# Two transformer layers mixing a gated linear recurrence and sparse attention

A Trainium2 kernel in Tile, and a series of changes to it. Each change is traced through the code, then its result is given.

The kernel runs `DEPTH` = 2 layers over 512 tokens, and each layer combines four gated-recurrence heads (`hg_*`), eight attention heads (`nsa_*`, `cmp_*`), an output projection, a gated FFN and two norms. Projections run on TensorE as three products of high and low float32r parts (`mm3`) into PSUM, which ScalarE and VectorE evacuate. Relative-position biases are made once in `setup`: a one-hot matmul fills `rv` in DRAM, from which `strip` (through `Z`) and `cstrip` (through `csd`) load the bias tiles. SBUF and PSUM tiles share slots by tag, for example 11 slots for tag `a`, and the framework tracks each tile's accesses and places the semaphore waits. `nsa_all` weaves other projections between attention steps through `hooks`.

## The inputs

The reference program's inputs, by name, type and shape:

~~~text
x: float32 [1, 512, 1024]
w_in: float32 [2, 1024, 3352]
hg_lb_param: float32 [2, 512]
hg_norm_w: float32 [2, 128]
cmp_pos_k: float32 [2, 32, 64]
cmp_w1_k: float32 [2, 2048, 128]
cmp_w2_k: float32 [2, 128, 64]
cmp_pos_v: float32 [2, 32, 64]
cmp_w1_v: float32 [2, 2048, 128]
cmp_w2_v: float32 [2, 128, 64]
rel_bias: float32 [32, 8]
w_out: float32 [2, 1024, 1024]
ln1_g: float32 [2, 1024]
ln1_b: float32 [2, 1024]
w_ffn_gate: float32 [2, 1024, 2816]
w_ffn_up: float32 [2, 1024, 2816]
w_ffn_down: float32 [2, 2816, 1024]
ln2_g: float32 [2, 1024]
ln2_b: float32 [2, 1024]
~~~

## The kernel

This version passes the check below.

~~~python
import math
from contextlib import ExitStack
import numpy as np
import concourse.bass as bass
import concourse.tile as tile
from concourse import mybir
from concourse._compat import with_exitstack
F32 = mybir.dt.float32
F32R = mybir.dt.float32r
U8 = mybir.dt.uint8
AF = mybir.ActivationFunctionType
OP = mybir.AluOpType
AX = mybir.AxisListType.X
D, S, DEPTH, DFF = 1024, 512, 2, 2816
NK, NT, NF = D // 128, S // 128, DFF // 128
ALPHA = (2.0 * DEPTH) ** 0.25
NEG = 1e30
NZ = 640
RVL = NZ + 16 * 63
COLS = dict(hq=0, hf=512, hi=1024, hg=1536, nq=2048, kc=2560, vc=2688, ks=2816, vs=2944, kw=3072, vw=3200, gt=3328)
FEAT = ["hf0", "hq0", "hf1", "hq1", "hf2", "hq2", "hf3", "hq3", "ks0", "kw0", "kc0", "vc0", "nq0", "nq1", "nq2", "nq3"]
GELU_C = math.sqrt(2.0 / math.pi)
def ap_of(t, offset, dims):
    return bass.AP(tensor=t.tensor, offset=t.offset + offset, ap=dims)
class Kern:
    def __init__(self, tc, io):
        self.tc, self.nc, self.io = tc, tc.nc, io
    def small(self, w, name, dt=F32, tag="n"):
        return self.sb.tile([128, w], dt, name=name, tag="sm" + tag, bufs=dict(n=8, h=4, l=6, s=4)[tag])
    def m(self, shape, name, dt=F32, tag="n"):
        return self.sb.tile(shape, dt, name=name, tag="m" + tag, bufs=2)
    def ps(self, tag, shape=None):
        bufs = dict(d=2, s=2, t=2, h=1, o=1)[tag]
        return self.pp.tile(shape or [128, 512], F32, name="ps_" + tag, tag=tag, bufs=bufs)
    def big(self, name, dt=F32):
        return self.sb.tile([128, 4, 512], dt, name=name, tag="a", bufs=11)
    def load_w(self, src, w=1024, tag=None):
        nc = self.nc
        raw = self.sb.tile([128, 1024], F32, name="wraw", tag="wr", bufs=2)
        nc.sync.dma_start(raw[:, :w], src)
        if tag is None:
            hi = [self.sb.tile([128, 1024], F32R, name="whi", tag="wh", bufs=3)]
            lo = [self.sb.tile([128, 1024], F32R, name="wlo", tag="wl", bufs=3)]
            step = 1024
        else:
            hi, lo = ([self.sb.tile([128, 512], F32R, name="wx", tag=tag[0], bufs=tag[1]) for _ in range(2)] for _ in range(2))
            step = 512
        with self.tc.high_priority(offset=3000):
            for i in range(0, w, step):
                n = min(step, w - i)
                h, o = hi[i // step][:, :n], lo[i // step][:, :n]
                nc.scalar.copy(h, raw[:, i:i + n])
                nc.vector.tensor_tensor(o, raw[:, i:i + n], h.bitcast(F32), op=OP.subtract)
        return lambda c, n: (hi[c // step][:, c % step:c % step + n], lo[c // step][:, c % step:c % step + n])
    def mm3(self, out, ah, al, bh, bl, start, stop):
        t = self.nc.tensor
        first = t.matmul(out, ah, bh, start=start, stop=False)
        t.matmul(out, ah, bl, start=False, stop=False)
        t.matmul(out, al, bh, start=False, stop=stop)
        return first
    def feat_mm(self, pt, w, x, n0=0, n1=S):
        XH, XL = x
        for k in range(NK):
            self.mm3(pt[:, n0:n1], *w(k * 128, 128), XH[k // 4][:, k % 4, n0:n1], XL[k // 4][:, k % 4, n0:n1], k == 0, k == NK - 1)
    def feats(self, srcs, x, consume, split):
        if not split:
            for i, s in enumerate(srcs):
                w = self.load_w(s)
                pt = self.ps("d")
                self.feat_mm(pt, w, x)
                consume(i, pt)
            return
        ws, pts = [], []
        for i, s in enumerate(srcs):
            ws.append(self.load_w(s, tag=None if i < 3 else ("at", 8)))
            pts.append(self.ps("ddsso"[i]))
        for n0 in (0, S // 2):
            for i in range(len(srcs)):
                self.feat_mm(pts[i], ws[i], x, n0, n0 + S // 2)
                if n0:
                    consume(i, pts[i])
    def tok_mm(self, pts, w, xs, ks, k0, k1, halves=((0, 1),)):
        for hs in halves:
            for i, k in enumerate(ks):
                for t in [2 * h + e for h in hs for e in range(2)]:
                    wh, wl = w(i * 256, 256)
                    m = self.mm3(pts[t // 2][:, (t % 2) * 256:(t % 2 + 1) * 256], *xs(k, t), wh, wl,
                                 k == k0 and t % 2 == 0, k == k1 and t % 2 == 1)
                    if k == k0:
                        if t % 2 == 0:
                            first = m
                        else:
                            self.tc.add_manual_dep(m.ins, first.ins.name, mybir.DependencyInfo(
                                mybir.DependencyClass.NoSync, mybir.DependencyReason.DATA), reason="bank start")
    def xs_of(self, x):
        XH, XL = x
        def f(k, t):
            s = slice(t * 128, (t + 1) * 128)
            return XH[k // 4][:, k % 4, s], XL[k // 4][:, k % 4, s]
        return f
    def setup(self):
        nc, io = self.nc, self.io
        x = ([self.big("xh", F32R) for _ in range(2)], [self.big("xl", F32R) for _ in range(2)])
        self.x = x
        for kq in range(2):
            raw = self.big("xraw")
            for k in range(4):
                nc.scalar.dma_start(raw[:, k], io["xT"][(4 * kq + k) * 128:(4 * kq + k + 1) * 128, :])
            for k in range(4):
                nc.scalar.copy(x[0][kq][:, k], raw[:, k])
                nc.vector.tensor_tensor(x[1][kq][:, k], raw[:, k], x[0][kq][:, k].bitcast(F32), op=OP.subtract)
        cp = self.cp
        self.ident = cp.tile([128, 128], F32, name="ident")
        nc.gpsimd.dma_start(self.ident, io["ident"])
        self.masks = cp.tile([128, 5, 128], U8, name="masks")
        mf = self.sb.tile([128, 1024], F32, name="wraw", tag="wr", bufs=2)
        nc.gpsimd.dma_start(mf[:, :640], io["masks"])
        nc.vector.tensor_copy(self.masks.rearrange("p a b -> p (a b)"), mf[:, :640])
        lbp = cp.tile([128, 2, 4], F32, name="lbp")
        nc.gpsimd.dma_start(lbp, io["lb"])
        rbx = cp.tile([33, 8], F32, name="rbx")
        nc.gpsimd.dma_start(rbx, io["rbx"])
        self.valid = cp.tile([128, 1], F32, name="valid")
        nc.gpsimd.dma_start(self.valid, io["valid"])
        self.mhalf = cp.tile([128, 4], F32, name="mhalf")
        nc.gpsimd.memset(self.mhalf, -0.5)
        mx = self.small(4, "lbm")
        nc.vector.tensor_tensor(mx, lbp[:, 0], lbp[:, 1], op=OP.max)
        e = cp.tile([128, 2, 4], F32, name="lbe")
        nc.vector.tensor_tensor(e, lbp, mx[:, None, :].to_broadcast([128, 2, 4]), op=OP.subtract)
        nc.scalar.activation(e, e, AF.Exp)
        sm = self.small(4, "lbs")
        nc.vector.tensor_tensor(sm, e[:, 0], e[:, 1], op=OP.add)
        nc.vector.reciprocal(sm, sm)
        nc.vector.tensor_tensor(e, e, sm[:, None, :].to_broadcast([128, 2, 4]), op=OP.mult)
        self.lb = cp.tile([128, 2, 4], F32, name="lbv")
        nc.vector.tensor_tensor(self.lb[:, 0], e[:, 0], e[:, 1], op=OP.add)
        nc.vector.tensor_tensor(self.lb[:, 0], self.lb[:, 0], e[:, 0], op=OP.subtract)
        nc.vector.tensor_scalar(self.lb[:, 1], self.lb[:, 0], -1.0, 1.0, op0=OP.mult, op1=OP.add)
        self.KC = [cp.tile([128, 2, 32], F32R, name="kch"), cp.tile([128, 2, 32], F32R, name="kcl")]
        for t in self.KC:
            nc.gpsimd.memset(t.bitcast(F32), 0.0)
        self.VZ = cp.tile([128, 4, 128], F32R, name="vz")
        nc.gpsimd.memset(self.VZ.bitcast(F32), 0.0)
        self.VC = [cp.tile([32, 128], F32R, name=f"vc{g}") for g in range(2)]
        self.rv = self.dr.tile([8, RVL], F32, name="rv")
        for c in range(0, RVL, 412):
            oh = self.m([33, 412], "oh")
            nc.gpsimd.dma_start(oh, io["oh"][:, c:c + 412])
            pt = self.ps("s")
            nc.tensor.matmul(pt[:8, :412], rbx, oh, start=True, stop=True)
            r = self.m([8, 412], "rvs")
            nc.vector.tensor_copy(r, pt[:8, :412])
            nc.gpsimd.dma_start(self.rv[:, c:c + 412], r)
        self.Z = self.dr.tile([8, 128 * (NZ + 1)], F32, name="Z")
        for h in range(8):
            nc.gpsimd.dma_start(ap_of(self.Z, h * self.Z.shape[1], [[NZ + 1, 128], [1, NZ]]),
                                ap_of(self.rv, h * RVL, [[0, 128], [1, NZ]]))
        self.csd = self.dr.tile([128, 448], F32, name="csd")
        for a in range(8):
            nc.gpsimd.dma_start(self.csd[16 * a:16 * a + 16].rearrange("p (h m) -> p h m", h=8),
                                ap_of(self.rv, NZ + 7 - a, [[63, 16], [RVL, 8], [1, 56]]))
    def strip(self, h):
        st = self.sb.tile([128, 512], F32, name="strip", tag="st", bufs=2)
        self.nc.gpsimd.dma_start(st, ap_of(self.Z, h * self.Z.shape[1] + 127, [[NZ, 128], [1, 512]]))
        return st
    def cstrip(self, g):
        cs = self.sb.tile([128, 512], F32, name="cstrip", tag="st", bufs=2)
        self.nc.gpsimd.dma_start(cs[:, :448], self.csd)
        c3 = cs[:, :448].rearrange("p (h m) -> p h m", h=8)
        return [c3[:, 4 * g:4 * g + 4, 8 * q:8 * q + 32] for q in range(4)]
    def hg_gate(self, l, h, pt):
        nc = self.nc
        F = self.sb.tile([128, 512], F32, name="hgF", tag="f", bufs=6)
        K = self.sb.tile([128, 512], F32, name="hgK", tag="f", bufs=6)
        with self.tc.high_priority(offset=1000):
            nc.scalar.activation(F, pt, AF.Sigmoid)
            nc.scalar.activation(K, pt, AF.Sigmoid, scale=-1.0)
        if l > 0:
            nc.vector.tensor_scalar(F, F, self.lb[:, 1, h:h + 1], self.lb[:, 0, h:h + 1], op0=OP.mult, op1=OP.add)
            nc.vector.tensor_scalar(K, K, self.lb[:, 1, h:h + 1], None, op0=OP.mult)
        self.F[h], self.K[h] = F, K
    def hg_q(self, h, pt):
        Q = self.sb.tile([128, 512], F32, name="hgQ", tag="f", bufs=6)
        with self.tc.high_priority(offset=1000):
            self.nc.scalar.copy(Q, pt)
        self.Q[h] = Q
    def hg_levels(self, h, tag):
        nc = self.nc
        F, K, Q = self.F[h], self.K[h], self.Q[h]
        dg = self.sb.tile([128, 4, 128], F32, name="atd", tag="at", bufs=8)
        a7 = self.sb.tile([128, 2, 128], F32, name="at7", tag="a7", bufs=4)
        a8 = self.sb.tile([128, 2, 256], F32, name="at8", tag="at", bufs=8)
        self.AT[h] = (dg, a7, a8)
        def blk(j):
            return slice(j * 128, (j + 1) * 128)
        for lev in range(-1, 9):
            p = self.ps(tag)
            if lev < 7:
                p4 = p.rearrange("p (j t) -> p j t", t=128)
                for j in range(4):
                    if lev < 0:
                        nc.tensor.matmul(p4[:, j], K[:, blk(j)], Q[:, blk(j)], start=True, stop=True)
                    else:
                        o, q = (a.rearrange("p (n two w) -> p n two w", two=2, w=1 << lev)[:, :, 1] for a in (p4[:, j], Q[:, blk(j)]))
                        nc.tensor.matmul(o, K[:, blk(j)], q, start=True, stop=True)
                if lev < 0:
                    nc.vector.tensor_tensor(dg, p4, self.ident[:, None, :].to_broadcast([128, 4, 128]), op=OP.mult)
                    nc.vector.tensor_tensor(Q, Q, F, op=OP.mult)
                elif lev < 5:
                    w = 1 << lev
                    n = 64 // w
                    nc.vector.copy_predicated(
                        dg.rearrange("p j (n two w) -> p j n two w", two=2, w=w)[:, :, :, 1],
                        self.masks[:, lev:lev + 1].rearrange("p j (n two w) -> p j n two w", two=2, w=w)[:, :, :, 1]
                        .to_broadcast([128, 4, n, w]),
                        p4.rearrange("p j (n two w) -> p j n two w", two=2, w=w)[:, :, :, 1])
                else:
                    w = 1 << lev
                    for s in range(0, 128, 2 * w):
                        nc.scalar.copy(dg[s:s + w, :, s + w:s + 2 * w], p4[s:s + w, :, s + w:s + 2 * w])
            elif lev == 7:
                for i in range(2):
                    nc.tensor.matmul(p[:, blk(i)], K[:, blk(2 * i)], Q[:, blk(2 * i + 1)], start=True, stop=True)
                nc.scalar.copy(a7.rearrange("p a b -> p (a b)"), p[:, :256])
            else:
                for i in range(2):
                    nc.tensor.matmul(p[:, i * 256:(i + 1) * 256], K[:, blk(i)], Q[:, 256:], start=True, stop=True)
                nc.scalar.copy(a8.rearrange("p a b -> p (a b)"), p)
            yield
            if 0 <= lev < 8:
                w = 1 << lev
                n = 512 // (2 * w)
                Fv, Kv, Qv = (t.rearrange("p (n two w) -> p n two w", two=2, w=w) for t in (F, K, Q))
                nc.vector.tensor_tensor(Qv[:, :, 1], Qv[:, :, 1], Fv[:, :, 0, 0:1].to_broadcast([128, n, w]), op=OP.mult)
                nc.vector.tensor_tensor(Kv[:, :, 0], Kv[:, :, 0], Fv[:, :, 1, 0:1].to_broadcast([128, n, w]), op=OP.mult)
                if lev < 7:
                    nc.vector.tensor_tensor(Fv[:, :, 0, 0], Fv[:, :, 0, 0], Fv[:, :, 1, 0], op=OP.mult)
    def hg_pair(self, h):
        a, b = self.hg_levels(h, "h"), self.hg_levels(h + 1, "t")
        for _ in range(11):
            next(a, None)
            next(b, None)
    def hg_out(self, h, gn):
        nc = self.nc
        dg, a7, a8 = self.AT[h]
        hs = slice(h * 128, (h + 1) * 128)
        V, G = self.V, self.G
        po = self.ps("h")
        p4 = po.rearrange("p (j t) -> p j t", t=128)
        terms = [[(dg[:, 0], 0)],
                 [(a7[:, 0], 0), (dg[:, 1], 1)],
                 [(a8[:, 0, :128], 0), (a8[:, 1, :128], 1), (dg[:, 2], 2)],
                 [(a8[:, 0, 128:], 0), (a8[:, 1, 128:], 1), (a7[:, 1], 2), (dg[:, 3], 3)]]
        for t in range(4):
            for i, (a, j) in enumerate(terms[t]):
                nc.tensor.matmul(p4[:, t], a, V[:, j, hs], start=i == 0, stop=i == len(terms[t]) - 1)
        ss = self.small(4, "ss", tag="h")
        y = self.m([128, 4, 128], "hy", tag="h")
        for t in range(4):
            nc.scalar.activation(y[:, t], p4[:, t], AF.Square, accum_out=ss[:, t:t + 1])
        nc.vector.tensor_scalar(ss, ss, 1.0 / 128, 1e-6, op0=OP.mult, op1=OP.add)
        rs = self.small(4, "rs", tag="h")
        nc.gpsimd.tensor_tensor(rs, ss, self.mhalf, op=OP.pow)
        for t in range(4):
            nc.vector.scalar_tensor_tensor(y[:, t], p4[:, t], rs[:, t:t + 1], G[:, t, hs], op0=OP.mult, op1=OP.mult)
        pt = self.ps("h")
        for t in range(4):
            nc.tensor.transpose(pt[:, t * 128:(t + 1) * 128], y[:, t], self.ident)
        yh, yl = self.yat(h)
        nc.scalar.activation(yh, pt, AF.Copy, scale=gn)
        nc.vector.scalar_tensor_tensor(yl, pt, gn, yh.bitcast(F32), op0=OP.mult, op1=OP.subtract)
    def dup_k(self, b, pt):
        nc = self.nc
        KH, KL = self.KHL
        with self.tc.high_priority(offset=1000):
            for g in range(2):
                src = pt[g * 64:(g + 1) * 64]
                a, o = g * 64, 64 - g * 64
                i = 2 * b + g
                nc.scalar.copy(KH[a:a + 64, i], src)
                nc.scalar.copy(KH[o:o + 64, i], src)
                nc.vector.tensor_tensor(KL[a:a + 64, i], src, KH[a:a + 64, i].bitcast(F32), op=OP.subtract)
                nc.scalar.copy(KL[o:o + 64, i], KL[a:a + 64, i].bitcast(F32))
    def take_q(self, u, pt):
        nc = self.nc
        for i in range(2):
            q = self.sb.tile([128, 512], F32R, name="qs", tag="qs", bufs=4)
            src = pt[i * 64:(i + 1) * 64]
            a, o = i * 64, 64 - i * 64
            with self.tc.high_priority(offset=1000):
                nc.scalar.activation(q[a:a + 64], src, AF.Copy, scale=-0.125)
                nc.vector.scalar_tensor_tensor(q[o:o + 64], src, -0.125, q[a:a + 64].bitcast(F32),
                                               op0=OP.mult, op1=OP.subtract)
            self.QS[2 * u + i] = q
    def take_vsg(self, t, pt):
        nc = self.nc
        p4 = pt[:, :256].rearrange("p (c d) -> p c d", d=64)
        o = self.VT[:, t].rearrange("p (c e) -> p c e", e=128)
        with self.tc.high_priority(offset=1000):
            nc.scalar.copy(o[:, :, :64], p4)
            nc.vector.tensor_tensor(o[:, :, 64:], p4, o[:, :, :64].bitcast(F32), op=OP.subtract)
            nc.scalar.activation(self.gt[:, t], pt[:, 256:280], AF.Sigmoid)
    def compress(self, l, kind, pt, sp):
        nc = self.nc
        pos = sp[:, 192 + 16 * kind:208 + 16 * kind]
        v = pt.rearrange("p (n c) -> p c n", c=16)
        U = []
        for half in range(2):
            u = self.sb.tile([128, 8, 2, 31], F32, name="cu", tag="e", bufs=4)
            for jj in range(2):
                rows = slice(jj * 64, jj * 64 + 64)
                for g in range(2):
                    nc.vector.tensor_tensor(u[rows, :, g, :], v[g * 64:(g + 1) * 64, jj::2, half:half + 31],
                                            pos[rows, half * 8:half * 8 + 8, None].to_broadcast([64, 8, 31]), op=OP.add)
            U.append(u)
        ph = self.ps("s")
        for half in range(2):
            for j in range(8):
                if j % 4 == 0:
                    w1 = self.sb.tile([128, 512], F32, name="w1", tag="pt", bufs=4)
                    nc.gpsimd.dma_start(w1, self.io["w1"][l, kind, half][:, j * 128:(j + 4) * 128])
                nc.tensor.matmul(ph[:, :62], w1[:, j % 4 * 128:(j % 4 + 1) * 128], U[half][:, j].rearrange("p g n -> p (g n)"),
                                 start=half == 0 and j == 0, stop=half == 1 and j == 7)
        hx = self.small(62, "hx")
        nc.vector.tensor_copy(hx, ph[:, :62])
        t = self.small(62, "gt1")
        nc.vector.tensor_tensor(t, hx, hx, op=OP.mult)
        nc.vector.tensor_scalar(t, t, 0.044715, 1.0, op0=OP.mult, op1=OP.add)
        nc.vector.tensor_tensor(t, t, hx, op=OP.mult)
        nc.scalar.activation(t, t, AF.Tanh, scale=GELU_C)
        nc.vector.scalar_tensor_tensor(t, t, 1.0, hx, op0=OP.add, op1=OP.mult)
        if kind == 0:
            p2 = self.ps("s")
            nc.tensor.matmul(p2[:, :62], sp[:, 0:128], t, start=True, stop=True)
            pv = p2[:, :62].rearrange("p (g n) -> p g n", n=31)
            kh, kl = (c[:, :, :31] for c in self.KC)
            nc.scalar.activation(kh, pv, AF.Copy, scale=0.5)
            nc.vector.scalar_tensor_tensor(kl, pv, 0.5, kh.bitcast(F32), op0=OP.mult, op1=OP.subtract)
        else:
            for g in range(2):
                p2 = self.ps("s")
                nc.tensor.matmul(p2[:31, :64], t[:, g * 31:(g + 1) * 31], sp[:, 128:192], start=True, stop=True)
                vc = self.VC[g]
                nc.scalar.activation(vc[:31, :64], p2[:31, :64], AF.Copy, scale=0.5)
                nc.vector.scalar_tensor_tensor(vc[:31, 64:], p2[:31, :64], 0.5, vc[:31, :64].bitcast(F32),
                                               op0=OP.mult, op1=OP.subtract)
    def cmp_probs(self, g):
        nc = self.nc
        cs = self.cstrip(g)
        p = self.ps("s")
        p4 = p.rearrange("p (q h n) -> p q h n", h=4, n=32)
        for qt in range(4):
            for hh in range(4):
                q = self.QS[4 * g + hh][:, qt * 128:(qt + 1) * 128]
                o = p4[:, 3 - qt, hh]
                nc.tensor.matmul(o, q, self.KC[0][:, g], start=True, stop=False)
                nc.tensor.matmul(o, q, self.KC[1][:, g], start=False, stop=True)
        T = self.m([128, 16, 32], "cT")
        for q in range(4):
            nc.vector.tensor_tensor(T[:, 4 * q:4 * q + 4], p4[:, q], cs[q], op=OP.add)
        mn = self.small(16, "cmn")
        nc.vector.tensor_reduce(mn, T, axis=AX, op=OP.min)
        nc.vector.tensor_tensor(T, T, mn[:, :, None].to_broadcast([128, 16, 32]), op=OP.subtract)
        nc.scalar.activation(T, T, AF.Exp, scale=-1.0)
        r = self.small(16, "cr")
        nc.vector.tensor_reduce(r, T, axis=AX, op=OP.add)
        nc.vector.reciprocal(r, r)
        for qt in range(4):
            nc.vector.tensor_tensor(r[:, (3 - qt) * 4:(4 - qt) * 4], r[:, (3 - qt) * 4:(4 - qt) * 4],
                                    self.gt[:, qt, 4 * g:4 * g + 4], op=OP.mult)
        nc.vector.tensor_scalar(r[:, 12:16], r[:, 12:16], self.valid, None, op0=OP.mult)
        nc.vector.tensor_tensor(T, T, r[:, :, None].to_broadcast([128, 16, 32]), op=OP.mult)
        self.cT = T
    def cmp_turn(self, g):
        nc, T = self.nc, self.cT
        for hh in range(4):
            nc.scalar.copy(self.VZ[32 * hh:32 * hh + 31, hh], self.VC[g][:31].bitcast(F32))
        pt = self.ps("s")
        for qt in range(4):
            nc.tensor.transpose(pt[:, qt * 128:(qt + 1) * 128],
                                T[:, (3 - qt) * 4:(4 - qt) * 4].rearrange("p h n -> p (h n)"), self.ident)
        ph = self.sb.tile([128, 512], F32R, name="pch", tag="pc", bufs=2)
        pl = self.sb.tile([128, 512], F32R, name="pcl", tag="pc", bufs=2)
        nc.scalar.copy(ph, pt)
        nc.vector.tensor_tensor(pl, pt, ph.bitcast(F32), op=OP.subtract)
        self.PC = (ph, pl)
    def nsa_scores(self, h, b):
        nc = self.nc
        g = h // 4
        q = self.QS[h]
        KH, KL = self.KHL
        if b == 0:
            self.st = self.strip(h)
        st = self.st
        e1 = self.sb.tile([128, 512], F32, name="e1", tag="e", bufs=4)
        e2 = self.sb.tile([128, 256], F32, name="e2", tag="e2", bufs=2)
        e3 = self.sb.tile([128, 512], F32, name="e3", tag="e", bufs=4)
        E = [e1[:, 0:128], e2[:, 0:256], e1[:, 128:512], e3]
        mn, sm = self.small(4, "mn"), self.small(4, "sm")
        for qt in range(4):
            n = 128 * (qt + 1)
            if qt == 1:
                p = p0[:, 128:384]
            else:
                p0 = self.ps("s")
                p = p0[:, :n]
            qq = q[:, qt * 128:(qt + 1) * 128]
            nc.tensor.matmul(p, qq, KH[:, 2 * b + g, :n], start=True, stop=False)
            nc.tensor.matmul(p, qq, KL[:, 2 * b + g, :n], start=False, stop=True)
            if qt == 0:
                continue
            for a, pa in ((0, p0[:, :128]), (1, p)) if qt == 1 else ((qt, p),):
                na = 128 * (a + 1)
                nc.vector.tensor_tensor_reduce(out=E[a], in0=pa, in1=st[:, 512 - na:], scale=1.0, scalar=3e38,
                                               op0=OP.add, op1=OP.min, accum_out=mn[:, a:a + 1])
                nc.scalar.activation(E[a], E[a], AF.Exp, bias=mn[:, a:a + 1], scale=-1.0,
                                     accum_out=sm[:, a:a + 1])
        nc.vector.reciprocal(sm, sm)
        nc.vector.tensor_tensor(sm, sm, self.gt[:, :, 8 * (b + 1) + h], op=OP.mult)
        for qt in range(4):
            if qt < 3:
                nc.vector.tensor_scalar(E[qt], E[qt], sm[:, qt:qt + 1], None, op0=OP.mult)
            else:
                nc.scalar.activation(E[qt], E[qt], AF.Copy, scale=sm[:, qt:qt + 1])
        self.E[h, b] = E
    def nsa_pv(self, h, b):
        nc = self.nc
        g = h // 4
        E = self.E.pop((h, b))
        if b == 0:
            self.po = self.ps("o")
        po = self.po
        for js in ((0,), (1,), (2, 3)):
            p = self.ps("t")
            c = 0
            for j in js:
                for qt in range(j, 4):
                    nc.tensor.transpose(p[:, c:c + 128], E[qt][:, j * 128:(j + 1) * 128], self.ident)
                    c += 128
            ph = self.sb.tile([128, 512], F32R, name="pth", tag="pt", bufs=4)
            pl = self.sb.tile([128, 512], F32R, name="ptl", tag="pt", bufs=4)
            nc.scalar.copy(ph[:, :c], p[:, :c])
            nc.vector.tensor_tensor(pl[:, :c], p[:, :c], ph[:, :c].bitcast(F32), op=OP.subtract)
            c = 0
            for j in js:
                n = 512 - 128 * j
                w = self.VT[:, j, (2 * b + g) * 128:(2 * b + g + 1) * 128]
                nc.tensor.matmul(po[:, 128 * j:], w, ph[:, c:c + n], start=b == 0 and j == 0, stop=False)
                nc.tensor.matmul(po[:, 128 * j:], w, pl[:, c:c + n], start=False, stop=False)
                c += n
    def nsa_fin(self, h):
        nc = self.nc
        g, hh = h // 4, h % 4
        po = self.po
        for i in range(2):
            nc.tensor.matmul(po, self.VZ[:, hh], self.PC[i], start=False, stop=i == 1)
        if h % 2 == 0:
            self.yv = self.sb.tile([128, 512], F32, name="yv", tag="yv", bufs=2)
        r0 = 64 * (h % 2)
        tmp = self.m([128, 512], "ytmp")
        nc.scalar.copy(tmp[0:64], po[64:128])
        nc.vector.tensor_tensor(self.yv[r0:r0 + 64], po[0:64], tmp[0:64], op=OP.add)
        if h % 2:
            yh, yl = self.yat(4 + h // 2)
            nc.scalar.copy(yh, self.yv)
            nc.vector.tensor_tensor(yl, self.yv, yh.bitcast(F32), op=OP.subtract)
    def yat(self, k):
        t = self.Y[k // 2]
        if t is None:
            t = self.Y[k // 2] = self.big("y", F32R)
        return t[:, k % 2], t[:, 2 + k % 2]
    def nsa_all(self, hooks):
        steps = [(i // 2, i % 2) for i in range(16)]
        self.cmp_probs(0)
        self.nsa_scores(*steps[0])
        for i, (h, b) in enumerate(steps):
            if i + 1 < 16:
                self.nsa_scores(*steps[i + 1])
            if i == 8:
                self.cmp_probs(1)
            self.nsa_pv(h, b)
            if i in (0, 8):
                self.cmp_turn(i // 8)
            if b:
                self.nsa_fin(h)
            for f in hooks.get(i, []):
                f()
    def ln_params(self, l, which):
        p = self.big("lnp")
        self.nc.gpsimd.dma_start(p, ap_of(self.io["ln"], (2 * l + which) * 2048, [[0, 128], [512, 4], [1, 512]]))
        return p.rearrange("p a b -> p (a b)")
    def norm(self, t, r, p, x, res):
        nc = self.nc
        st = self.stats[t]
        mv = self.small(2, "mv", tag="l")
        nc.vector.bn_aggr(mv, st.rearrange("p (a b) -> p a b", b=6))
        nc.vector.tensor_scalar(mv[:, 1:2], mv[:, 1:2], 1e-5, None, op0=OP.add)
        rs = self.small(1, "rstd", tag="l")
        nc.gpsimd.tensor_tensor(rs, mv[:, 1:2], self.mhalf[:, 0:1], op=OP.pow)
        nc.vector.scalar_tensor_tensor(r, r, mv[:, 0:1], p[:, :1024], op0=OP.subtract, op1=OP.mult)
        nc.vector.scalar_tensor_tensor(r, r, rs, p[:, 1024:], op0=OP.mult, op1=OP.add)
        if x is not None:
            for kq in range(2):
                pt = self.ps("t")
                p4 = pt.rearrange("p (k t) -> p k t", t=128)
                for k in range(4):
                    c = (4 * kq + k) * 128
                    nc.tensor.transpose(p4[:, k], r[:, c:c + 128], self.ident)
                xh = x[0][kq][:, :, t * 128:(t + 1) * 128]
                xl = x[1][kq][:, :, t * 128:(t + 1) * 128]
                nc.scalar.copy(xh, p4)
                nc.vector.tensor_tensor(xl, p4, xh.bitcast(F32), op=OP.subtract)
        if res is not None:
            nc.gpsimd.dma_start(res[t * 128:(t + 1) * 128, :], r)
    def layer(self, l):
        nc, io, tc = self.nc, self.io, self.tc
        x = self.x
        feat = lambda name: io["wf"][l, FEAT.index(name)]
        self.F, self.K, self.Q, self.AT, self.QS, self.E = {}, {}, {}, {}, {}, {}
        sp = self.cp.tile([128, 225], F32, name="sp", tag="sp", bufs=1)
        nc.gpsimd.dma_start(sp, io["sp"][l])
        gn = sp[:, 224:225]
        def hgq(i0):
            def f(i, pt):
                (self.hg_q(i0 + i // 2, pt) if i % 2 else self.hg_gate(l, i0 + i // 2, pt))
            return f
        def tok256(src, consume):
            pts = [self.ps("d") for _ in range(2)]
            for i in range(2):
                w = self.load_w(src[i])
                self.tok_mm(pts, w, self.xs_of(x), [4 * i + a for a in range(4)], 0, NK - 1, ((0,), (1,)))
            for b in range(2):
                consume(b, pts[b].rearrange("p (t c) -> p t c", c=256))
        def take_v(q):
            def f(b, p):
                with tc.high_priority(offset=1000):
                    nc.scalar.copy(self.V[:, 2 * b:2 * b + 2, q * 256:(q + 1) * 256], p)
            return f
        def take_g(q):
            def f(b, p):
                o = self.G[:, 2 * b:2 * b + 2, q * 256:(q + 1) * 256]
                with tc.high_priority(offset=1000):
                    nc.scalar.activation(o, p, AF.Sigmoid)
                    nc.vector.tensor_tensor(o, p, o, op=OP.mult)
            return f
        self.Y = [None] * 4
        def first(i, pt):
            hgq(0)(i, pt) if i < 4 else self.compress(l, 0, pt, sp)
        self.feats([feat(n) for n in ("hf0", "hq0", "hf1", "hq1", "kc0")], x, first, True)
        self.hg_pair(0)
        self.feats([feat("vc0")], x, lambda i, pt: self.compress(l, 1, pt, sp), False)
        self.VT = self.big("vt", F32R)
        self.gt = self.sb.tile([128, 4, 24], F32, name="gates", tag="gt", bufs=1)
        ws = [self.load_w(io["wv"][l][:, k0 * 280:k1 * 280], (k1 - k0) * 280) for k0, k1 in ((0, 3), (3, 6), (6, 8))]
        xs = self.xs_of(x)
        for tp in range(2):
            pts = [self.ps("d") for _ in range(2)]
            for k in range(NK):
                wh, wl = ws[k // 3](k % 3 * 280, 280)
                for i in range(2):
                    self.mm3(pts[i][:, :280], *xs(k, 2 * tp + i), wh, wl, k == 0, k == NK - 1)
            for i in range(2):
                self.take_vsg(2 * tp + i, pts[i])
        self.G = self.big("g")
        for q in range(2):
            tok256(io["wt"][l, 1, q], take_g(q))
        self.feats([feat(n) for n in ("hf2", "hq2", "hf3", "hq3")], x, hgq(2), False)
        self.hg_pair(2)
        self.KHL = (self.big("kh", F32R), self.big("kl", F32R))
        self.feats([feat("ks0"), feat("kw0")], x, lambda i, pt: self.dup_k(i, pt), False)
        self.feats([feat("nq0"), feat("nq1")], x, lambda i, pt: self.take_q(i, pt), False)
        def val():
            self.V = self.big("v")
            for q in range(2):
                tok256(io["wt"][l, 0, q], take_v(q))
        def outs(a, b):
            def f():
                for h in range(a, b):
                    self.hg_out(h, gn)
            return f
        def nq(u):
            return lambda: self.feats([feat(f"nq{u}")], x, lambda i, pt: self.take_q(u, pt), False)
        R, rows = [], []
        def rblocks():
            R.extend(self.big("r") for _ in range(2))
            rows.extend(R[t // 2].rearrange("p a b -> p (a b)")[:, (t % 2) * 1024:(t % 2 + 1) * 1024] for t in range(NT))
        def quart(b, q):
            return R[b].rearrange("p a b -> p (a b)").rearrange("p (t c) -> p t c", c=1024)[:, :, q * 256:(q + 1) * 256]
        def ysf(k, t):
            yh, yl = self.yat(k)
            return yh[:, t * 128:(t + 1) * 128], yl[:, t * 128:(t + 1) * 128]
        def v2(p):
            return p.rearrange("p (t c) -> p t c", c=256)
        def stats(b, q):
            for t in (2 * b, 2 * b + 1):
                nc.vector.bn_stats(self.stats[t][:, q * 6:(q + 1) * 6], rows[t][:, q * 256:(q + 1) * 256])
        def first_half(q):
            def f():
                pts = [self.ps("d") for _ in range(2)]
                self.tok_mm(pts, self.load_w(io["wo"][l, q, 0]), ysf, range(4), 0, 3, ((0,), (1,)))
                for b in range(2):
                    xr = self.sb.tile([128, 2, 256], F32, name="xr", tag="f", bufs=6)
                    for i in range(2):
                        t = 2 * b + i
                        nc.gpsimd.dma_start(xr[:, i], self.xres[t * 128:(t + 1) * 128, q * 256:(q + 1) * 256])
                    nc.vector.scalar_tensor_tensor(quart(b, q), xr, ALPHA, v2(pts[b]), op0=OP.mult, op1=OP.add)
            return f
        self.nsa_all({0: [val], 2: [outs(0, 2)], 3: [nq(2)], 4: [outs(2, 4)], 5: [nq(3)],
                      6: [rblocks, first_half(0)], 8: [first_half(1)], 10: [first_half(2)], 12: [first_half(3)]})
        self.stats = [self.small(24, "st", tag="s") for _ in range(NT)]
        ws = [self.load_w(io["wo"][l, q, 1], tag=None if q < 3 else ("f", 6)) for q in range(4)]
        for b in range(2):
            for q in range(4):
                pts = {b: self.ps("d")}
                self.tok_mm(pts, ws[q], ysf, range(4, 8), 4, 7, ((b,),))
                nc.vector.tensor_tensor(quart(b, q), v2(pts[b]), quart(b, q), op=OP.add)
                stats(b, q)
        lnp = self.ln_params(l, 0)
        x1 = ([self.big("xh", F32R) for _ in range(2)], [self.big("xl", F32R) for _ in range(2)])
        for t in range(NT):
            self.norm(t, rows[t], lnp, x1, None)
        slots = []
        for i in range(4):
            b = self.big("hb", F32R)
            slots += [b[:, j] for j in range(4)]
        for tag, n in (("f", 6), ("at", 8), ("qs", 4), ("e", 4), ("pt", 4), ("yv", 2)):
            for _ in range(n):
                slots.append(self.sb.tile([128, 512], F32R, name="h_" + tag, tag=tag, bufs=n))
        H = []
        pend = {}
        def ffn(i, pt):
            if i % 2 == 0:
                s = self.m([128, 512], "silu")
                with tc.high_priority(offset=1000):
                    nc.scalar.activation(s, pt, AF.Silu)
                pend[0] = s
            else:
                s = pend.pop(0)
                hh, hl = slots[2 * len(H)], slots[2 * len(H) + 1]
                with tc.high_priority(offset=1000):
                    nc.vector.tensor_tensor(s, pt, s, op=OP.mult)
                    nc.scalar.copy(hh, s)
                    nc.vector.tensor_tensor(hl, s, hh.bitcast(F32), op=OP.subtract)
                H.append((hh, hl))
        srcs = [s for u in range(NF) for s in (io["wg"][l, u], io["wu"][l, u])]
        self.feats(srcs[:5], x1, ffn, True)
        self.feats(srcs[5:], x1, lambda i, pt: ffn(i + 5, pt), False)
        def hsf(k, t):
            s = slice(t * 128, (t + 1) * 128)
            return H[k][0][:, s], H[k][1][:, s]
        self.stats = [self.small(24, "st", tag="s") for _ in range(NT)]
        last = l == DEPTH - 1
        def down(q, pts, halves, ends):
            for i in range(6):
                n = min(4, NF - 4 * i)
                w = self.load_w(io["wd"][l, q][:, i * 1024:i * 1024 + n * 256], n * 256)
                self.tok_mm(pts, w, hsf, [4 * i + a for a in range(n)], 0, NF - 1, ends if i in (0, 5) else halves)
            for b in pts:
                nc.vector.scalar_tensor_tensor(quart(b, q), quart(b, q), ALPHA, v2(pts[b]), op0=OP.mult, op1=OP.add)
                stats(b, q)
        for q in range(3):
            down(q, {b: self.ps("d") for b in range(2)}, ((0, 1),), ((0,), (1,)))
        for b in range(2):
            down(3, {b: self.ps("d")}, ((b,),), ((b,),))
        lnp = self.ln_params(l, 1)
        if last:
            x2, res = None, io["out"]
        else:
            x2 = ([self.big("xh", F32R) for _ in range(2)], [self.big("xl", F32R) for _ in range(2)])
            res = self.x2d = self.dr.tile([S, D], F32, name=f"x2d{l}")
        for t in range(NT):
            self.norm(t, rows[t], lnp, x2, res)
        self.x, self.xres = x2, res
    def run(self):
        tc, nc = self.tc, self.nc
        with ExitStack() as ctx:
            self.cp = ctx.enter_context(tc.tile_pool(name="cp", bufs=1))
            self.sb = ctx.enter_context(tc.tile_pool(name="sb", bufs=1))
            self.dr = ctx.enter_context(tc.tile_pool(name="dr", bufs=1, space=bass.MemoryType.DRAM))
            self.pp = ctx.enter_context(tc.tile_pool(name="pp", bufs=1, space=bass.MemoryType.PSUM))
            self.setup()
            self.xres = self.io["x"]
            for l in range(DEPTH):
                self.layer(l)
def bucket(n):
    n = np.maximum(n, 0)
    nf = np.maximum(n, 1).astype(np.float32)
    large = 16 + (np.log(nf / np.float32(16)) / np.float32(math.log(8.0)) * np.float32(16)).astype(np.int32)
    return np.where(n < 16, n, np.minimum(large, 31))
def layout(inp):
    f = {k: np.asarray(v) for k, v in inp.items()}
    L = DEPTH
    a = {}
    a["x"] = f["x"].reshape(S, D)
    a["xT"] = a["x"].T
    w = f["w_in"]
    def feat(c0):
        return w[:, :, c0:c0 + 128].reshape(L, NK, 128, 128).transpose(0, 2, 1, 3).reshape(L, 128, 1024)
    def tok(m):
        k, n = m.shape[1] // 128, m.shape[2] // 256
        return m.reshape(L, k, 128, n, 256).transpose(0, 3, 2, 1, 4).reshape(L, n, 128, k * 256)
    def tok4(m):
        t = tok(m)
        return t.reshape(L, t.shape[1], 128, -1, 1024).transpose(0, 1, 3, 2, 4)
    a["wf"] = np.stack([feat(COLS[n[:2]] + 128 * int(n[2])) for n in FEAT], 1)
    a["wt"] = np.stack([tok4(w[:, :, 1024:1536]), tok4(w[:, :, 1536:2048])], 1)
    wv = np.concatenate([w[:, :, 2944:3072], w[:, :, 3200:3352]], 2)
    a["wv"] = wv.reshape(L, NK, 128, 280).transpose(0, 2, 1, 3).reshape(L, 128, NK * 280)
    a["wo"] = tok4(f["w_out"])
    a["wd"] = tok(f["w_ffn_down"])
    for k, n in (("wg", "w_ffn_gate"), ("wu", "w_ffn_up")):
        a[k] = f[n].reshape(L, NK, 128, NF, 128).transpose(0, 3, 2, 1, 4).reshape(L, NF, 128, 1024)
    w1 = np.stack([f["cmp_w1_k"], f["cmp_w1_v"]], 1)
    a["w1"] = w1.reshape(L, 2, 2, 8, 128, 128).transpose(0, 1, 2, 4, 3, 5).reshape(L, 2, 2, 128, 1024)
    pos = [f[n].reshape(L, 16, 2, 64).transpose(0, 2, 3, 1).reshape(L, 128, 16) for n in ("cmp_pos_k", "cmp_pos_v")]
    a["sp"] = np.concatenate([f["cmp_w2_k"], f["cmp_w2_k"], f["cmp_w2_v"], pos[0], pos[1], f["hg_norm_w"][:, :, None]], 2)
    a["lb"] = f["hg_lb_param"].reshape(L, 4, 128).transpose(2, 0, 1)
    a["rbx"] = np.concatenate([f["rel_bias"], np.full((1, 8), NEG, np.float32)], 0)
    a["ln"] = np.stack([f["ln1_g"], f["ln1_b"], f["ln2_g"], f["ln2_b"]], 1)
    b, k = np.arange(16)[:, None], np.arange(63)[None, :]
    dist = 511 - np.concatenate([np.arange(NZ), (46 + 16 * k - b).reshape(-1)])
    oh = np.zeros((33, RVL), np.float32)
    oh[bucket(dist), np.arange(RVL)] = np.where(dist >= 0, -1.0, 0.0)
    oh[32] = dist < 0
    a["oh"] = oh
    a["ident"] = np.eye(128, dtype=np.float32)
    i = np.arange(128)
    mk = [((i[:, None] >> (e + 1)) == (i[None, :] >> (e + 1))) & ((i[:, None] >> e) % 2 == 0) & ((i[None, :] >> e) % 2 == 1)
          for e in range(5)]
    a["masks"] = np.stack(mk, 1).astype(np.float32).reshape(128, 640)
    a["valid"] = (i >= 31).astype(np.float32)[:, None]
    return {k: np.ascontiguousarray(v) for k, v in a.items()}
def kernel(**inputs):
    import concourse.bacc as bacc
    from concourse.bass_utils import run_bass_kernel_spmd
    nc = bacc.Bacc("TRN2", target_bir_lowering=False, num_devices=1)
    arrays = {f"in_{k}": v for k, v in layout(inputs).items()}
    io = {k[3:]: nc.dram_tensor(k, v.shape, mybir.dt.from_np(v.dtype), kind="ExternalInput").ap()
          for k, v in arrays.items()}
    out = nc.dram_tensor("out_0_dram", (S, D), F32, kind="ExternalOutput")
    io["out"] = out.ap()
    with tile.TileContext(nc, schedule_with_timeline_sim=True) as tc:
        Kern(tc, io).run()
    r = run_bass_kernel_spmd(nc, [arrays], core_ids=[0])
    return r.results[0]["out_0_dram"].reshape(1, S, D)
~~~

## The check

Each version is built for the chip and then run in the instruction-level simulator with its race detector on. The run must end, and the outputs must be finite and agree with the reference within bounds. A version can fail by a data race (a PSUM bank conflict among them), a semaphore race, a deadlock, NaN or inf, wrong values, a read of memory that it has not written, or a refusal by the build. The simulator fills memory that was never written with NaN and refuses most reads of bytes that still belong to an earlier tile. Tile gives a tile its slot at its first write; tiles of one tag take their slots in the order in which the code first writes them, while other ready work may be reordered; a deadlock over slots is found when the kernel is built.

## Change 1, to the kernel above

~~~diff
--- before.py
+++ after.py
@@ -718,8 +718,7 @@
     a["lb"] = f["hg_lb_param"].reshape(L, 4, 128).transpose(2, 0, 1)
     a["rbx"] = np.concatenate([f["rel_bias"], np.full((1, 8), NEG, np.float32)], 0)
     a["ln"] = np.stack([f["ln1_g"], f["ln1_b"], f["ln2_g"], f["ln2_b"]], 1)
-    b, k = np.arange(16)[:, None], np.arange(63)[None, :]
-    dist = 511 - np.concatenate([np.arange(NZ), (46 + 16 * k - b).reshape(-1)])
+    dist = 511 - np.arange(RVL)
     oh = np.zeros((33, RVL), np.float32)
     oh[bucket(dist), np.arange(RVL)] = np.where(dist >= 0, -1.0, 0.0)
     oh[32] = dist < 0
@@ -740,7 +739,7 @@
           for k, v in arrays.items()}
     out = nc.dram_tensor("out_0_dram", (S, D), F32, kind="ExternalOutput")
     io["out"] = out.ap()
-    with tile.TileContext(nc, schedule_with_timeline_sim=True) as tc:
+    with tile.TileContext(nc) as tc:
         Kern(tc, io).run()
     r = run_bass_kernel_spmd(nc, [arrays], core_ids=[0])
     return r.results[0]["out_0_dram"].reshape(1, S, D)
~~~

The change fills every column of `oh` from `dist = 511 - np.arange(RVL)`, dropping the separate formula for columns from `NZ` on, and builds with `TileContext` without `schedule_with_timeline_sim=True`. Two things are to be checked: whether the columns of `rv` that `csd` gathers hold the compressed blocks' distances, and whether the default scheduling order gives every tile a slot without deadlock.

Row `16a + i` of `csd` takes, for `m` from 0 to 55, column 640 + 7 - a + 63i + m of `rv`, by `ap_of(self.rv, NZ + 7 - a, [[63, 16], [RVL, 8], [1, 56]])`. These columns lie between 640 and 1647. `dist = 511 - np.arange(RVL)` gives them -136 + a - 63i - m, and the largest, at a = 7, i = m = 0, is -129. Row 32 of `oh` is 1 in all of them, so all of `csd` is `NEG`. The compressed blocks need 353 + 16a + i - 16m.

In `cmp_probs` fp32 values near 1e30 lie about 7.6e22 apart, so the score vanishes in the sum. `mn` equals every entry, `Exp` returns 1, and each of the 32 columns gets 1/32, future blocks included.

`TileContext(nc)` leaves instructions, tags and `bufs` alone. Within a tag first writes keep code order, so issuing one ready instruction takes no slot from an earlier tile; what can issue is the same set under either order. Slots hold, and the compressed branch weighs all its blocks alike.

Verdict: it gives wrong values.

Result: the version gave wrong values.

~~~text
output 0 (1, 512, 1024): relative error 9.492e-02 (under 2e-2 is asked for); farthest at (0, 364, 390): 0.22234994173049927 for -0.6682243347167969
~~~

## Change 2, to the kernel above

~~~diff
--- before.py
+++ after.py
@@ -718,8 +718,7 @@
     a["lb"] = f["hg_lb_param"].reshape(L, 4, 128).transpose(2, 0, 1)
     a["rbx"] = np.concatenate([f["rel_bias"], np.full((1, 8), NEG, np.float32)], 0)
     a["ln"] = np.stack([f["ln1_g"], f["ln1_b"], f["ln2_g"], f["ln2_b"]], 1)
-    b, k = np.arange(16)[:, None], np.arange(63)[None, :]
-    dist = 511 - np.concatenate([np.arange(NZ), (46 + 16 * k - b).reshape(-1)])
+    dist = 511 - np.arange(RVL)
     oh = np.zeros((33, RVL), np.float32)
     oh[bucket(dist), np.arange(RVL)] = np.where(dist >= 0, -1.0, 0.0)
     oh[32] = dist < 0
~~~

The change computes `dist` in `layout` as `511 - np.arange(RVL)` for all columns, in place of two concatenated ranges, and leaves the device code as it is. Two things are to be checked: whether the first `NZ` columns of `rv`, which `Z` and `strip` use, keep their distances, and whether the columns from `NZ` on match the offsets and steps with which `csd` is gathered.

For a column c below `NZ` = 640 both formulas give 511 - c. `Z` stores `rv` for partition p from p * 641, and `strip` reads element 127 + 640p + j, which is 641p + (127 - p + j). That is column 127 - p + j, between 0 and 638, with distance 384 + p - j. The strips keep their distances.

`csd` row `16a + i` reads column 640 + 7 - a + 63i + m through `[[63, 16], [RVL, 8], [1, 56]]`. The step of 63 expects a table of 16 rows by 63 columns, in which one step of `m` lowers the distance by 16 and one step of `i` raises it by 1. The new `dist` falls by 1 per column there, from -129 at column 640 down to -1136 at column 1647.

Every gathered column is negative, so `oh[32] = dist < 0` sets it and `csd` holds 1e30 throughout. In `cmp_probs` the fp32 sum with 1e30 drops the score, `T` minus `mn` is 0, and all 32 columns share one weight. Compressed attention ignores scores and causality.

Verdict: it gives wrong values.

Result: the version gave wrong values.

~~~text
output 0 (1, 512, 1024): relative error 9.492e-02 (under 2e-2 is asked for); farthest at (0, 364, 390): 0.22234994173049927 for -0.6682180762290955
~~~

## Change 3, to the kernel above

~~~diff
--- before.py
+++ after.py
@@ -15,8 +15,7 @@
 NK, NT, NF = D // 128, S // 128, DFF // 128
 ALPHA = (2.0 * DEPTH) ** 0.25
 NEG = 1e30
-NZ = 640
-RVL = NZ + 16 * 63
+RVL = 1152
 COLS = dict(hq=0, hf=512, hi=1024, hg=1536, nq=2048, kc=2560, vc=2688, ks=2816, vs=2944, kw=3072, vw=3200, gt=3328)
 FEAT = ["hf0", "hq0", "hf1", "hq1", "hf2", "hq2", "hf3", "hq3", "ks0", "kw0", "kc0", "vc0", "nq0", "nq1", "nq2", "nq3"]
 GELU_C = math.sqrt(2.0 / math.pi)
@@ -144,31 +143,39 @@
         nc.gpsimd.memset(self.VZ.bitcast(F32), 0.0)
         self.VC = [cp.tile([32, 128], F32R, name=f"vc{g}") for g in range(2)]
         self.rv = self.dr.tile([8, RVL], F32, name="rv")
-        for c in range(0, RVL, 412):
-            oh = self.m([33, 412], "oh")
-            nc.gpsimd.dma_start(oh, io["oh"][:, c:c + 412])
+        self.Z = self.dr.tile([8, 128 * (RVL + 1) + RVL], F32, name="Z")
+        for c in range(0, RVL, 512):
+            n = min(512, RVL - c)
+            oh = self.m([33, 512], "oh")
+            nc.gpsimd.dma_start(oh[:, :n], io["oh"][:, c:c + n])
             pt = self.ps("s")
-            nc.tensor.matmul(pt[:8, :412], rbx, oh, start=True, stop=True)
-            r = self.m([8, 412], "rvs")
-            nc.vector.tensor_copy(r, pt[:8, :412])
-            nc.gpsimd.dma_start(self.rv[:, c:c + 412], r)
-        self.Z = self.dr.tile([8, 128 * (NZ + 1)], F32, name="Z")
+            nc.tensor.matmul(pt[:8, :n], rbx, oh[:, :n], start=True, stop=True)
+            r = self.m([8, 512], "rvs")
+            nc.vector.tensor_copy(r[:, :n], pt[:8, :n])
+            nc.gpsimd.dma_start(self.rv[:, c:c + n], r[:, :n])
         for h in range(8):
-            nc.gpsimd.dma_start(ap_of(self.Z, h * self.Z.shape[1], [[NZ + 1, 128], [1, NZ]]),
-                                ap_of(self.rv, h * RVL, [[0, 128], [1, NZ]]))
-        self.csd = self.dr.tile([128, 448], F32, name="csd")
-        for a in range(8):
-            nc.gpsimd.dma_start(self.csd[16 * a:16 * a + 16].rearrange("p (h m) -> p h m", h=8),
-                                ap_of(self.rv, NZ + 7 - a, [[63, 16], [RVL, 8], [1, 56]]))
+            b = self.big("zb").rearrange("p a b -> p (a b)")[:, :RVL]
+            nc.gpsimd.dma_start(b, ap_of(self.rv, h * RVL, [[0, 128], [1, RVL]]))
+            nc.gpsimd.dma_start(ap_of(self.Z, h * self.Z.shape[1], [[RVL + 1, 128], [1, RVL]]), b)
+        self.csd = self.dr.tile([2, 128, 512], F32, name="csd")
+        for g in range(2):
+            cs = self.m([128, 4, 4, 32], "cs")
+            for hh in range(4):
+                b = self.big("zb").rearrange("p a b -> p (a b)")[:, :1024]
+                o = (4 * g + hh) * self.Z.shape[1] + 127 + 31
+                nc.gpsimd.dma_start(b[:, :896], ap_of(self.Z, o, [[RVL, 128], [1, 896]]))
+                for q in range(4):
+                    src = b[:, q * 128:q * 128 + 512].rearrange("p (n s) -> p n s", s=16)[:, :, 0]
+                    nc.vector.tensor_copy(cs[:, q, hh, :], src)
+            nc.gpsimd.dma_start(self.csd[g], cs.rearrange("p a b c -> p (a b c)"))
     def strip(self, h):
         st = self.sb.tile([128, 512], F32, name="strip", tag="st", bufs=2)
-        self.nc.gpsimd.dma_start(st, ap_of(self.Z, h * self.Z.shape[1] + 127, [[NZ, 128], [1, 512]]))
+        self.nc.gpsimd.dma_start(st, ap_of(self.Z, h * self.Z.shape[1] + 127, [[RVL, 128], [1, 512]]))
         return st
     def cstrip(self, g):
         cs = self.sb.tile([128, 512], F32, name="cstrip", tag="st", bufs=2)
-        self.nc.gpsimd.dma_start(cs[:, :448], self.csd)
-        c3 = cs[:, :448].rearrange("p (h m) -> p h m", h=8)
-        return [c3[:, 4 * g:4 * g + 4, 8 * q:8 * q + 32] for q in range(4)]
+        self.nc.gpsimd.dma_start(cs, self.csd[g])
+        return cs
     def hg_gate(self, l, h, pt):
         nc = self.nc
         F = self.sb.tile([128, 512], F32, name="hgF", tag="f", bufs=6)
@@ -357,8 +364,7 @@
                 nc.tensor.matmul(o, q, self.KC[0][:, g], start=True, stop=False)
                 nc.tensor.matmul(o, q, self.KC[1][:, g], start=False, stop=True)
         T = self.m([128, 16, 32], "cT")
-        for q in range(4):
-            nc.vector.tensor_tensor(T[:, 4 * q:4 * q + 4], p4[:, q], cs[q], op=OP.add)
+        nc.vector.tensor_tensor(T, p.rearrange("p (a n) -> p a n", n=32), cs.rearrange("p (a n) -> p a n", n=32), op=OP.add)
         mn = self.small(16, "cmn")
         nc.vector.tensor_reduce(mn, T, axis=AX, op=OP.min)
         nc.vector.tensor_tensor(T, T, mn[:, :, None].to_broadcast([128, 16, 32]), op=OP.subtract)
@@ -718,8 +724,7 @@
     a["lb"] = f["hg_lb_param"].reshape(L, 4, 128).transpose(2, 0, 1)
     a["rbx"] = np.concatenate([f["rel_bias"], np.full((1, 8), NEG, np.float32)], 0)
     a["ln"] = np.stack([f["ln1_g"], f["ln1_b"], f["ln2_g"], f["ln2_b"]], 1)
-    b, k = np.arange(16)[:, None], np.arange(63)[None, :]
-    dist = 511 - np.concatenate([np.arange(NZ), (46 + 16 * k - b).reshape(-1)])
+    dist = 511 - np.arange(RVL)
     oh = np.zeros((33, RVL), np.float32)
     oh[bucket(dist), np.arange(RVL)] = np.where(dist >= 0, -1.0, 0.0)
     oh[32] = dist < 0
@@ -740,7 +745,7 @@
           for k, v in arrays.items()}
     out = nc.dram_tensor("out_0_dram", (S, D), F32, kind="ExternalOutput")
     io["out"] = out.ap()
-    with tile.TileContext(nc, schedule_with_timeline_sim=True) as tc:
+    with tile.TileContext(nc) as tc:
         Kern(tc, io).run()
     r = run_bass_kernel_spmd(nc, [arrays], core_ids=[0])
     return r.results[0]["out_0_dram"].reshape(1, S, D)
~~~

The change sets `RVL` to 1152, builds `Z` and `csd` through `zb` and `cs` tiles in SBUF, adds the compressed bias in one instruction, and drops the timeline scheduling option. Two things are to be checked: whether reads of `Z` at pitch `RVL` meet only written elements of the right distance, and whether the order of `cs` agrees with the order of `p` in `cmp_probs`.

`Z` is written at pitch `RVL + 1` = 1153, 1152 elements per partition, so element 1153p + 1152 of each row and the last 1152 elements of each head stay unwritten. `strip` reads 127 + 1152p + j, which is 1153p + (127 - p + j): columns 0 to 638. The `zb` load reads 158 + 1152p + j for j below 896: columns 31 to 1053. Both stay under 1152. With `dist = 511 - np.arange(RVL)` they give 384 + p - j and 353 + p - j, the token-to-key distances.

The copy into `cs[:, q, hh, :]` takes j = 128q + 16n, at most 880, inside the 896 loaded elements, and yields 353 + p - 128q - 16n. With q = 3 - qt that is 128qt + p - (16n + 31), the distance to the end of block n. `cs` flattens as (q, hh, n), and `p4` views `p` as `"p (q h n) -> p q h n"` with h = 4, n = 32. The single `tensor_tensor` pairs 16 rows of 32 in the same order, covering all of `T`, so every score meets its own bias. The 16 `zb` tiles are released by DMAs and copies that need no later tile of tag `a`, and dropping the option changes only the order of ready work.

Verdict: it passes the check.

Result: the version passed the check.
